# A change to a kernel

A Trainium2 kernel in raw Bass. Each change is traced through the code before it is run; then its result is given, and at the end why.

## The inputs

From the reference program:

~~~python
D_MODEL = 2048
BATCH = 1
SEQ = 256
DEPTH = 1
DEC_BATCH = 8
DEC_SEQ = 8
PAST_LEN = 1024
PAGE_SIZE = 128
N_HEADS = 16
HEAD_DIM = 64
KV_HEADS = 4
NSA_WIDTH = N_HEADS * HEAD_DIM
KV_WIDTH = KV_HEADS * HEAD_DIM
ROT_DIM = HEAD_DIM // 4
ROPE_THETA = 500000.0
L_CMP = 32
STRIDE = 16
CMP_R = L_CMP // STRIDE
CMP_HIDDEN = 128
L_SEL = 64
SEL_RATIO = L_SEL // STRIDE
SEL_INNER = (L_SEL - L_CMP) // STRIDE + 1
TOP_N = 16
WINDOW = 512
WIN_QB = 128
SEL_QB = 32
SGU_WIDTH = D_MODEL // 2
SGU_GROUPS = 8
SGU_GROUP_DIM = SGU_WIDTH // SGU_GROUPS
CHUNK = 128
MIX_WIDTH = NSA_WIDTH + SGU_WIDTH
IN_COLS = NSA_WIDTH + 6 * KV_WIDTH + 3 * N_HEADS + 2 * SGU_WIDTH
N_MEM = 256
MEM_HEADS = 4
MEM_HEAD_DIM = 128
MEM_WIDTH = MEM_HEADS * MEM_HEAD_DIM
N_GROUPS = 4
EXPERTS_PER_GROUP = 4
N_EXPERTS = N_GROUPS * EXPERTS_PER_GROUP
TOP_K_IN_GROUP = 2
EXPERT_FF = 512
EPS = 1e-6
NEG_INF = -1e30
BIG = 1e9
kernel_name = 'nsa_gmlp_hybrid_step'
~~~

The reference program's inputs, by name, type and shape:

~~~text
x_prompt: float32 [1, 256, 2048]
x_sample: float32 [8, 8, 2048]
cache_cmp_k: float32 [1, 80, 128, 4, 64]
cache_cmp_v: float32 [1, 80, 128, 4, 64]
cache_sel_k: float32 [1, 80, 128, 4, 64]
cache_sel_v: float32 [1, 80, 128, 4, 64]
cache_win_k: float32 [1, 8, 512, 4, 64]
cache_win_v: float32 [1, 8, 512, 4, 64]
cache_mem_k: float32 [1, 8, 256, 4, 128]
cache_mem_v: float32 [1, 8, 256, 4, 128]
page_table: int32 [8, 8]
mem_prompt: float32 [1, 256, 2048]
w_in: float32 [1, 2048, 4656]
g_attn_norm: float32 [1, 2048]
pe_cmp_k: float32 [1, 32, 64]
w_cmp_k1: float32 [1, 2048, 128]
w_cmp_k2: float32 [1, 128, 64]
pe_cmp_v: float32 [1, 32, 64]
w_cmp_v1: float32 [1, 2048, 128]
w_cmp_v2: float32 [1, 128, 64]
g_sgu_v: float32 [1, 1024]
w_sgu: float32 [1, 8, 128, 128]
b_sgu: float32 [1, 8, 128]
g_nsa_out: float32 [1, 1024]
g_sgu_out: float32 [1, 1024]
w_out: float32 [1, 2048, 2048]
g_mem_norm: float32 [1, 2048]
g_mem_src: float32 [1, 2048]
w_mem_q: float32 [1, 2048, 512]
w_mem_k: float32 [1, 2048, 512]
w_mem_v: float32 [1, 2048, 512]
w_mem_o: float32 [1, 512, 2048]
g_moe_norm: float32 [1, 2048]
w_router_group: float32 [1, 2048, 4]
w_router_expert: float32 [1, 2048, 16]
w_exp_gate: float32 [1, 16, 2048, 512]
w_exp_up: float32 [1, 16, 2048, 512]
w_exp_down: float32 [1, 16, 512, 2048]
g_final: float32 [2048]
~~~

## The kernel

This version passes the check below. Parts that the changes do not touch are left out, as marked.

~~~python
from contextlib import ExitStack, contextmanager
import concourse.bass as bass
import numpy as np
from concourse import mybir
F32 = mybir.dt.float32
I32 = mybir.dt.int32
ALU = mybir.AluOpType
ACT = mybir.ActivationFunctionType
AX = mybir.AxisListType.X
D = 2048
P = 128
KC = D // P
SEQ = 256
NB = 8
NT = 8
NS = NB * NT
PAST = 1024
PAGE = 128
NPG = PAST // PAGE
NH = 16
HD = 64
NG = 4
NJ = NH // NG
KVW = NG * HD
ROT = 16
STRIDE = 16
CH = 128
NSUB = PAST // STRIDE
NCS = NSUB - 1
NSUBP = SEQ // STRIDE
NCP = NSUBP - 1
STRIDE_ROWS = PAGE // STRIDE
LSEL = 64
NBLK = PAST // LSEL
WIN = 512
# ... lines 36 to 41 stand in the diff
MW = MH * MD
NE = 16
FF = 512
EPS = 1e-6
NEG = -1e30
HUGE = 3e38
SCALE = HD ** -0.5
MSCALE = MD ** -0.5
Q_COLS = 1024
Z_COLS = IN_COLS - Q_COLS
C_KC, C_VC, C_KS, C_VS, C_KW, C_VW, C_G, C_U, C_V = 0, 256, 512, 768, 1024, 1280, 1536, 1584, 2608
TILES = 3
TOK = SEQ + NS
TURNS_MAX = NE + 2 * (SEQ + NS) // NS
BLANK = 1 << 20
def shape_constants():
    p = np.arange(P)
    rows = np.zeros((TILES, P))
    rows[0], rows[1] = p, P + p
    rows[2] = PAST + p % NT
# ... lines 62 to 69 left out
    parts = {
# ... lines 71 to 89 left out
        "first": np.tile(4.0 - np.arange(4), (P, 1)),
        "tile_over": np.tile(np.array([-1.0, NS, 2 * NS, 3 * NS, 4 * NS]), (P, 1)),
        "before": np.tile((np.arange(NE)[None, :] < np.arange(NE)[:, None]).reshape(1, -1) * 1.0, (P, 1)),
# ... lines 93 to 110 left out
        self.sem, self.n, self.turn, self.eng = sem, 0, 0, None
# ... lines 112 to 114 left out
    def link(self, ins):
        self.n += 1
        ins.then_inc(self.sem, 1)
        self.eng.wait_ge(self.sem, self.turn + self.n)
# ... lines 119 to 124 left out
def trunk(nc, A, out, scratch, const_at):
    top = ExitStack()
    with top:
        def sb(scope, name, shape, dt=F32):
            return scope.enter_context(nc.sbuf_tensor(name, shape, dt))
        kept_sems, phase_sems = [], []
        def sem(name, keep=False):
            handle = nc.alloc_semaphore(name=name)
            (kept_sems if keep else phase_sems).append(handle)
            return handle
# ... lines 135 to 138 left out
        bank2 = [top.enter_context(nc.psum_tensor(f"bank2_{i}", [P, 1024], F32)) for i in range(4)]
        bank = [bank2[i // 2][:, 512 * (i % 2):512 * (i % 2) + 512] for i in range(8)]
# ... lines 141 to 143 left out
        const = sb(top, "const", [P, n_const])
        def cst(name, **dims):
            a, n = const_at[name]
# ... lines 147 to 152 stand in the diff
        gain_moe = sb(top, "gain_moe", [P, KC])
        gain_mix = sb(top, "gain_mix", [P, KC])
        mem_scope = top.enter_context(ExitStack())
        mem_kT = mem_scope.enter_context(nc.sbuf_tensor("mem_kT", [P, MH, NMEM], F32, side="right"))
        mem_kv = mem_scope.enter_context(nc.sbuf_tensor("mem_kv", [P, 2, 2 * MW], F32, side="right"))
        window_out = sem("window_out", True)
        w_view = lambda name: A[name][0].rearrange("(p c) n -> p c n", c=KC)
# ... lines 160 to 166 stand in the diff
            pool.indirect_dma_start(out=raw[:, u, :], out_offset=None,
                                    in_=A[("cache_cmp_k", "cache_cmp_v")[u]][0].rearrange("p (n s) g d -> (p n) (s g d)", s=STRIDE),
                                    in_offset=bass.IndirectOffsetOnAxis(ap=cmp_rows[:, i:i + 1], axis=0)).then_inc(raw_loaded[u], 16)
# ... lines 170 to 190 stand in the diff
            x_loaded = [sem(f"x_loaded{r}") for r in range(TILES)]
            wk_loaded = [sem(f"wk_loaded{q}") for q in range(4)]
            first_loaded, gain_loaded, wv_loaded, const_loaded, pages_in, pages_cast, pages_spread = (sem(x) for x in (
                "first_loaded", "gain_loaded", "wv_loaded", "const_loaded", "pages_in", "pages_cast", "pages_spread"))
            squared, scaled, rooted, normed, turned, drained, mem_made, mem_kept = (sem("start_" + x) for x in (
                "squared", "scaled", "rooted", "normed", "turned", "drained", "mem_made", "mem_kept"))
            NORMS = [(mem_x[:, r, :], P, mem_loaded[r], gain_src, hmT[:, :, r * P:(r + 1) * P], hn[:, r, :]) for r in range(2)] \
# ... lines 198 to 200 left out
            with nc.Block() as block:
                @block.sync
                def _(sp):
                    sp.dma_start(mem_x[:, 0, :], A["mem_prompt"][0, 0:P]).then_inc(mem_loaded[0], 16)
                    sp.dma_start(const[:, 0:P], A["const"][:, 0:P]).then_inc(first_loaded, 16)
                    sp.dma_start(gain_src[:, :], A["g_mem_src"][0].rearrange("(p c) -> p c", c=KC)).then_inc(first_loaded, 16)
                    sp.dma_start(mem_x[:, 1, :], A["mem_prompt"][0, P:2 * P]).then_inc(mem_loaded[1], 16)
                    for q in range(4):
                        sp.dma_start(wbuf[0][:, 4 * q:4 * q + 4, :], w_view("w_mem_k")[:, 4 * q:4 * q + 4, :]).then_inc(wk_loaded[q], 16)
                    for r in range(2):
                        sp.dma_start(x0[:, r, :], A["x_prompt"][0, r * P:(r + 1) * P, :]).then_inc(x_loaded[r], 16)
# ... lines 212 to 225 stand in the diff
                    for k, (src, rows, loaded, _, _, to) in enumerate(NORMS):
                        act.wait_ge(loaded, 16)
                        if k >= 3:
                            act.wait_ge(turned, 4 * (k - 2))
                        act.activation(to, src, ACT.Square, accum_out=ms[0:rows, k:k + 1]).then_inc(squared, 1)
                        act.wait_ge(scaled, k + 1)
                        act.activation(ms[0:rows, k:k + 1], ms[0:rows, k:k + 1], ACT.Sqrt).then_inc(rooted, 1)
# ... lines 233 to 236 left out
                def _(dve):
                    own = dve_steps.on(dve)
                    def normalise(k):
                        src, rows, _, _, _, to = NORMS[k]
# ... lines 241 to 246 left out
                    def drain(k):
                        _, rows, _, gain, dst, _ = NORMS[k]
# ... lines 249 to 267 left out
                def _(pe):
                    def turn(k):
                        _, rows, _, _, _, of = NORMS[k]
# ... lines 271 to 298 left out
                    pe.wait_ge(const_loaded, 16 * 5)
                    pe.wait_ge(pages_cast, 1)
                    pe.matmul(bank[7][:, 0:NB // 2], cst("page_of")[0:2 * NPG, :], pages_f[:, :], start=True, stop=True).then_inc(pages_spread, 1)
        Z = sb(attn, "Z", [P, TILES, Z_COLS])
        qT = sb(attn, "qT", [P, 8, TOK])
        qrT = sb(attn, "qrT", [P, 8, TOK])
        kT = sb(attn, "kT", [P, 4, TOK])
# ... lines 306 to 326 stand in the diff
                return P if r < 2 else NS
            def q_jobs(c):
                return [([(j, src[0:tok_rows(r), r, P * j:P * j + P]) for j in range(NJ)], tok_rows(r), dst[:, 4 * c:4 * c + 4, r * P:r * P + tok_rows(r)])
                        for r in range(TILES) for src, dst in ((QQ, qT), (QR, qrT))]
# ... lines 331 to 338 stand in the diff
                        eng.wait_ge(turned, k + 1)
                        copy(dst, bank[3 + 4 * v][:, :].rearrange("p (c r) -> p c r", c=4)[:, :, 0:rows]).then_inc(copied[v], 1)
            with nc.Block() as block:
                @block.sync
                def _(sp):
                    stored = [0]
                    def store(dst, src):
                        stored[0] += 1
                        sp.dma_start(dst, src).then_inc(state_out, 16)
# ... lines 348 to 354 left out
                    def window(kind, col):
                        state(kind, col)
                        for b in range(NB):
# ... lines 358 to 379 stand in the diff
                            for kind, col in (("sel_k", C_KS), ("sel_v", C_VS)):
                                state(kind, col)
                                state_s(kind, col)
# ... lines 383 to 385 left out
                        if done == KC_:
# ... lines 387 to 396 stand in the diff
                    sp.wait_ge(v_ready, TILES)
                    store(out["sgu_v_s"][0].rearrange("b t n -> (b t) n"), Z[0:NS, 2, C_V:C_V + SW])
                    sp.wait_ge(gated, 1)
                    sp.dma_start(scratch["gates"], Z[0:NS, 2, C_G:C_G + 48]).then_inc(gates_stored, 16)
                    sp.wait_ge(state_out, 16 * stored[0])
                @block.gpsimd
# ... lines 403 to 409 stand in the diff
                def _(pe):
# ... lines 411 to 438 stand in the diff
                            for j, src in blocks:
                                mm = pe.transpose(bank[3 + 4 * (k % 2)][:, j * P:j * P + rows], src, ident[0:rows, 0:rows])
                            mm.then_inc(turned, 1)
# ... lines 442 to 448 stand in the diff
                        for u in range(2):
                            for m in range(KC):
                                mm = pe.matmul(bank[7][0:1, P * u:P * u + P], peT[:, u, m:m + 1], w1[:, u, m, :], start=(m == 0), stop=(m == KC - 1))
                        mm.then_inc(pe_summed, 1)
                    def pe_columns():
                        pe.wait_ge(pe_kept, 1)
# ... lines 455 to 508 stand in the diff
                    own = dve_steps.on(dve)
                    cos2 = cst("cos2", to="p (r n) -> p r n", r=TILES)
                    sin2 = cst("sin2", to="p (r n) -> p r n", r=TILES)
                    def rope(x, r, heads):
                        a, b = (t[:, 0:heads * ROT].rearrange("p (h d) -> p h d", d=ROT) for t in (ta, tb))
                        over = lambda v, k: v.unsqueeze(1).to_broadcast([P, heads, k])
                        dve.tensor_tensor(a, x, over(cos2[:, r, :], ROT), ALU.mult)
# ... lines 516 to 547 stand in the diff
                    own.link(dve.reciprocal(vms[:, :], vms[:, :]))
                    dve.wait_ge(vgain_loaded, 16)
                    for r in range(TILES):
                        v = Z[:, r, C_V:C_V + SW]
                        dve.scalar_tensor_tensor(out=v, in0=v, scalar=vms[:, r:r + 1], in1=vgain[:, :],
                                                 op0=ALU.mult, op1=ALU.mult).then_inc(v_ready, 1)
                    dve.wait_ge(pe_turned, 1)
                    dve.tensor_copy(peT[:, :, :], bank[3][:, 0:32].rearrange("p (u m) -> p u m", u=2)).then_inc(pe_copied, 1)
                    dve.wait_ge(pe_summed, 1)
                    for u, row in enumerate((ta, tb)):
                        ins = dve.tensor_copy(row[0:1, :], bank[7][0:1, P * u:P * u + P])
                    ins.then_inc(pe_kept, 1)
# ... lines 560 to 577 left out
        with ExitStack() as scope:
            LEAD = 3
            rawg = sb(scope, "rawg", [P, 2, STRIDE * KVW // 2])
            x_odd = sb(scope, "x_odd", [P, LEAD, 2 * NG * NSUB // 2])
            d_even = sb(scope, "d_even", [P, LEAD, 2 * NG * NSUB // 2])
# ... lines 583 to 589 stand in the diff
            sub_turned, diffs_made, odds_kept = (sem(x) for x in ("sub_turned", "diffs_made", "odds_kept"))
# ... lines 591 to 599 left out
                return bank[4 + u][:, 0:8 * HALF], bank[4 + u][:, 8 * HALF:8 * HALF + 8 * ODD], bank[3 + 3 * u][:, 0:8 * HALF]
# ... lines 601 to 606 stand in the diff
                        sp.dma_start(gates_ht[h * NT:(h + 1) * NT, :, :],
                                     scratch["gates"][:, 3 * h:3 * h + 3].rearrange("(b t) c -> t b c", b=NB)).then_inc(gates_loaded, 16)
                    for u in range(2):
                        src = out[("cmp_k_p", "cmp_v_p")[u]][0, 0].rearrange("(n s) g d -> n (s g d)", s=STRIDE)
                        for v in range(2):
# ... lines 612 to 618 stand in the diff
                    for u in range(2):
                        pool.tensor_tensor(w_both[:, u, :, :], w1[:, u, 0:8, :], w1[:, u, 8:16, :], ALU.add).then_inc(w_summed, 1)
# ... lines 621 to 684 left out
                def regroup(eng, copy, v, turn):
# ... lines 686 to 692 left out
                    half = raw[0:n, u, v * 2048:v * 2048 + 2048]
# ... lines 694 to 726 left out
                def _(dve):
                    def block_part(n):
                        src, dst = ((qT, q_bd), (qrT, qr_bd))[n // 4]
# ... lines 730 to 755 left out
                    def keep(turn):
# ... lines 757 to 759 left out
                        if turn % 2 == 0:
                            n = NCP if prompt else 2 * NCS
                            for h in range(2):
                                rows = slice(64 * h, 64 * h + 64)
                                src = bank[7][rows, 0:NG * n].rearrange("p (c g n) -> p c g n", c=2, g=2)[:, :, h, :]
                                dst = kcT_p[rows, :, :] if prompt else kcT[rows, :, i * n:i * n + n]
# ... lines 766 to 801 left out
                sem("c_" + x) for x in ("scored", "centred", "exp", "prob", "grouped", "turned", "gated"))
# ... lines 803 to 1061 left out
        mix = mix_scope.enter_context(nc.sbuf_tensor("mix", [P, TILES, D], F32, side="right"))
# ... lines 1063 to 1268 left out
                    def take(n):
                        r, c, j = STEPS[n]
                        keys, u = (r + 1) * P, n % 2
                        causal = cst("causal", to="p (r k) -> p r k", r=2)[:, r, 0:keys]
                        dve.wait_ge(scored, n + 1)
                        if n >= 4:
                            dve.wait_ge(turned, G_BEFORE[n - 3])
                        for y in range(4):
                            ins = dve.tensor_tensor_reduce(out=maps[n % 4][:, y, 0:keys], in0=bank2[u][:, :].rearrange("p (y k) -> p y k", y=4)[:, y, 0:keys],
                                                           in1=causal, scale=-SCALE, scalar=HUGE, op0=ALU.add, op1=ALU.min,
                                                           accum_out=stat[:, n % 4, 0, y:y + 1])
                        ins.then_inc(s_taken, 1)
# ... lines 1281 to 1410 left out
        with ExitStack() as scope:
# ... lines 1412 to 1436 left out
            SCORES = [bank2[2][:, :], bank2[3][:, :], bank[3]]
# ... lines 1438 to 1508 left out
                    def product(to, hT, r, chunks, w):
                        for c in range(chunks):
                            if r < 2:
                                mm = pe.matmul(to, hT[:, c, r * P:r * P + P], w(c, slice(0, 512)), start=(c == 0), stop=(c == chunks - 1))
                                continue
                            for h in range(2):
                                mm = pe.matmul(to[64 * h:64 * h + 64, 0:256], hT[:, c, r * P:r * P + NS], w(c, slice(256 * h, 256 * h + 256)),
                                               start=(c == 0), stop=(c == chunks - 1))
                        return mm
# ... lines 1518 to 1824 left out
        with ExitStack() as scope:
            side = lambda scope, name, shape: scope.enter_context(nc.sbuf_tensor(name, shape, F32, side="right"))
            part = side(scope, "part", [P, TILES * P])
            PAIRS = 2 * TILES
# ... lines 1829 to 1940 left out
                    L(dve.tensor_tensor(prior[:, :, :], cst("before", to="p (e f) -> p e f", e=NE),
                                        tiles[:, :].unsqueeze(1).to_broadcast([P, NE, NE]), ALU.mult))
# ... lines 1943 to 1983 left out
            side = lambda name, shape, dt=F32: scope.enter_context(nc.sbuf_tensor(name, shape, dt, side="right"))
# ... lines 1985 to 2172 left out
                    def finish(k):
                        r = ORDER[k]
                        rows = slice(0, P if r < 2 else NS)
                        dve.wait_ge(squared, k + 1)
                        dve.tensor_scalar(ms[rows, r:r + 1], ms[rows, r:r + 1], 1.0 / D, EPS, ALU.mult, ALU.add).then_inc(scaled, 1)
                        dve.wait_ge(rooted, k + 1)
                        own.link(dve.reciprocal(ms[rows, r:r + 1], ms[rows, r:r + 1]))
                        if k == 0:
                            dve.wait_ge(gf_loaded, 16)
                        dve.scalar_tensor_tensor(out=x[rows, r, :], in0=x[rows, r, :], scalar=ms[rows, r:r + 1], in1=gf[rows],
                                                 op0=ALU.mult, op1=ALU.mult).then_inc(ready, 1)
# ... lines 2184 to 2211 left out
    const, const_at = shape_constants()
# ... lines 2213 to 2222 left out
~~~

## The check

Each version is built for the chip and then run in the instruction-level simulator with its race detector on. The run must end, and the outputs must be finite and agree with the reference within bounds. A version can fail by a data race, a semaphore race, a deadlock, NaN or inf, wrong values, a read of memory that it has not written, or a refusal by the build. The simulator fills memory that was never written with NaN and refuses most reads of bytes that still belong to an earlier tile.

## Change 1, to the kernel above

~~~diff
--- before.py
+++ after.py
@@ -36,6 +36,7 @@
 SW = 1024
 SG = 8
 IN_COLS = 4656
+IN_WIDE = 524
 NMEM = 256
 MH = 4
 MD = 128
@@ -147,6 +148,7 @@
             v = const[:, a:a + n]
             return v.rearrange(dims.pop("to"), **dims) if dims else v
         ident = cst("ident")
+        GAP_END = const_at["group"][0]
         gain_attn = sb(top, "gain_attn", [P, KC])
         gain_src = sb(top, "gain_src", [P, KC])
         gain_mem = sb(top, "gain_mem", [P, KC])
@@ -160,7 +162,8 @@
         cmp_rows = sb(top, "cmp_rows", [P, NB // 2], I32)
         attn = top.enter_context(ExitStack())
         raw_scope = top.enter_context(ExitStack())
-        raw = raw_scope.enter_context(nc.sbuf_tensor("raw", [P, 2, STRIDE * KVW], F32, side="right"))
+        raw_wide = raw_scope.enter_context(nc.sbuf_tensor("raw", [P, KC * IN_WIDE], F32, side="right"))
+        raw = raw_wide[:, 0:2 * STRIDE * KVW].rearrange("p (u n) -> p u n", u=2)
         raw_loaded = [sem(f"raw_loaded{u}", True) for u in range(2)]
         def gather_cmp(pool, turn):
             u, i = turn % 2, turn // 2
@@ -170,21 +173,27 @@
         w1_scope = top.enter_context(ExitStack())
         right = lambda name, shape: w1_scope.enter_context(nc.sbuf_tensor(name, shape, F32, side="right"))
         w1 = right("w1", [P, 2, KC, CH])
-        pe_rows, peT, pe_bias = right("pe_rows", [KC, 2, P]), right("peT", [P, 2, KC]), right("pe_bias", [P, 2])
+        pe_rows, peT, pe_bias = right("pe_rows", [P, 2, P]), right("peT", [P, 2, KC]), right("pe_bias", [P, 2])
         w2k, w2v = right("w2k", [P, P]), right("w2v", [P, HD])
         gates_stored = sem("gates_stored", True)
         in_scope = top.enter_context(ExitStack())
         hT = in_scope.enter_context(nc.sbuf_tensor("hT", [P, KC, TOK], F32, side="right"))
         wbuf = [raw[:, :, :].rearrange("p u (c n) -> p (u c) n", n=512),
-                in_scope.enter_context(nc.sbuf_tensor("w_in1", [P, KC, 512], F32, side="right"))]
+                in_scope.enter_context(nc.sbuf_tensor("w_in1", [P, KC * IN_WIDE], F32, side="right"))]
+        w_sum = wbuf[1][:, :].rearrange("p (t c n) -> p t c n", t=4, c=KC // 2)
+        wbuf[1] = wbuf[1][:, 0:KC * 512].rearrange("p (c n) -> p c n", n=512)
         w_in = w_view("w_in")
-        w_in_loaded = sem("w_in_loaded")
+        w_in_loaded = [sem(f"w_in_loaded{v}") for v in range(2)]
+        def load_in(sp, v, a, width):
+            rows = slice(8 * v, 8 * v + 8)
+            sp.dma_start(raw_wide[:, 0:KC * width].rearrange("p (c n) -> p c n", n=width)[:, rows, :],
+                         w_in[:, rows, a:a + width]).then_inc(w_in_loaded[v], 16)
         with ExitStack() as scope:
             mem_x = sb(scope, "mem_x", [P, 2, D])
             x0 = sb(scope, "x0", [P, TILES, D])
             hn = sb(scope, "hn", [P, 3, D])
             hmT = sb(scope, "hmT", [P, KC, NMEM])
-            ms = sb(scope, "start_ms", [P, 5])
+            ms = const[:, P:P + 5]
             pages_T = sb(scope, "pages_T", [2 * NPG, NB // 2], I32)
             pages_f = sb(scope, "pages_f", [2 * NPG, NB // 2])
             mem_loaded = [sem(f"mem_loaded{r}") for r in range(2)]
@@ -212,14 +221,15 @@
                     sp.dma_start(x0[0:NS, 2, :], A["x_sample"].rearrange("b t n -> (b t) n")).then_inc(x_loaded[2], 16)
                     sp.dma_start(gain_attn[:, :], A["g_attn_norm"][0].rearrange("(p c) -> p c", c=KC)).then_inc(gain_loaded, 16)
                     sp.dma_start(wbuf[1][:, :, :], w_view("w_mem_v")).then_inc(wv_loaded, 16)
-                    sp.dma_start(const[:, P:], A["const"][:, P:]).then_inc(const_loaded, 16)
+                    sp.dma_start(const[:, GAP_END:], A["const"][:, GAP_END:]).then_inc(const_loaded, 16)
                     for dst, src in ((gain_mem, "g_mem_norm"), (gain_moe, "g_moe_norm")):
                         sp.dma_start(dst[:, :], A[src][0].rearrange("(p c) -> p c", c=KC)).then_inc(const_loaded, 16)
                     sp.dma_start(gain_mix[0:64, :], A["g_nsa_out"][0].rearrange("(p c) -> p c", c=KC)).then_inc(const_loaded, 16)
                     sp.dma_start(gain_mix[64:128, :], A["g_sgu_out"][0].rearrange("(p c) -> p c", c=KC)).then_inc(const_loaded, 16)
                     sp.dma_start(pages_T[:, :], A["page_table"].rearrange("(i u) n -> (u n) i", u=2), allow_slow_non_contiguous=True).then_inc(pages_in, 16)
                     sp.wait_ge(mem_made, 2)
-                    sp.dma_start(wbuf[0][:, :, :], w_in[:, :, 0:512]).then_inc(w_in_loaded, 16)
+                    for v in range(2):
+                        load_in(sp, v, 0, 512)
                     sp.wait_ge(const_loaded, 16 * 5)
                 @block.scalar
                 def _(act):
@@ -306,21 +316,25 @@
         with ExitStack() as scope:
             QQ, QR = (w1[:, :, :, :].rearrange("p u c n -> p (u c n)")[:, a:a + TILES * 512].rearrange("p (r n) -> p r n", n=512) for a in (0, TILES * 512))
             vgain = sb(scope, "vgain", [P, SW])
-            ta = sb(scope, "rope_a", [P, 128])
-            tb = sb(scope, "rope_b", [P, 128])
-            vjunk = sb(scope, "vjunk", [P, SW])
             vms = sb(scope, "vms", [P, TILES])
-            loaded = [w_in_loaded, sem("w_in_loaded1")]
-            ready = [sem(f"w_in_ready{u}") for u in range(2)]
-            taken_a, taken_d, roped, turned, v_squared, v_scaled, v_rooted, v_ready, gated, vgain_loaded, state_out, blank_q = (sem("w_in_" + x) for x in (
-                "taken_a", "taken_d", "roped", "turned", "v_squared", "v_scaled", "v_rooted", "v_ready", "gated", "vgain_loaded", "state_out", "blank_q"))
+            vjunk = QQ[:, 0:2, :].rearrange("p r n -> p (r n)")
+            gap = const[:, P:GAP_END]
+            ta, tb = gap[:, 0:128], gap[:, 128:256]
+            kept_p1, kept_p5, kept_u2, kept_u3 = (gap[:, a:a + IN_WIDE // 2] for a in range(256, 256 + 2 * IN_WIDE, IN_WIDE // 2))
+            s1 = sb(scope, "x_s1", [P, 2, 4, P])
+            s4 = sb(scope, "x_s4", [P, 2, 4, P])
+            s2 = mem_kv[:, :, 0:MW].rearrange("p v (c n) -> p v c n", n=P)
+            s3 = hT[:, 0:8, P:2 * P].rearrange("p (v c) n -> p v c n", v=2)
+            ready, kept, summed, w_summed, x_summed, k_out = (sem("w_in_" + x) for x in ("ready", "kept", "summed", "w_summed", "x_summed", "k_out"))
+            taken, roped, turned, v_squared, v_scaled, v_rooted, v_ready, gated, vgain_loaded, state_out, blank_q = (sem("w_in_" + x) for x in (
+                "taken", "roped", "turned", "v_squared", "v_scaled", "v_rooted", "v_ready", "gated", "vgain_loaded", "state_out", "blank_q"))
             copied = [sem(f"w_in_copied{v}") for v in range(2)]
             cw_loaded, pe_turned, pe_copied, pe_summed, pe_kept, pe_made = (sem(x) for x in (
                 "cw_loaded", "pe_turned", "pe_copied", "pe_summed", "pe_kept", "pe_made"))
-            GUV = [C_G, C_G + 420, C_G + 840, C_G + 1260, C_G + 1680, Z_COLS]
-            Q0, KS, Q1, KW, KC_, V2, V1, UV, GU, U1 = range(10)
+            GUV = [C_G, C_G + IN_WIDE, C_G + 2 * IN_WIDE, C_G + 3 * IN_WIDE, Z_COLS]
+            Q0, KS, Q1, KW, KC_, V1, UV, GU, U1 = range(9)
             COLS = {Q0: (0, 512), Q1: (512, 512), KS: (Q_COLS + C_KS, 512), KW: (Q_COLS + C_KW, 512), KC_: (Q_COLS + C_KC, 512)}
-            for n, k in ((V2, 4), (V1, 3), (UV, 2), (U1, 1), (GU, 0)):
+            for n, k in ((V1, 3), (UV, 2), (U1, 1), (GU, 0)):
                 COLS[n] = (Q_COLS + GUV[k], GUV[k + 1] - GUV[k])
             NT_IN = len(COLS)
             def tok_rows(r):
@@ -331,8 +345,22 @@
             k_jobs = [([(n, Z[0:tok_rows(r), r, col:col + P]) for n, col in enumerate((C_KS, C_KS + P, C_KW, C_KW + P))], tok_rows(r),
                        kT[:, :, r * P:r * P + tok_rows(r)]) for r in range(TILES)]
             m_jobs = [([(h, mem_kv[:, r, h * MD:(h + 1) * MD]) for h in range(MH)], P, mem_kT[:, :, r * P:(r + 1) * P]) for r in range(2)]
-            JOBS = {KS: m_jobs + q_jobs(0), KW: q_jobs(1), KC_: k_jobs}
-            J_BEFORE = {n: sum(len(JOBS.get(m, ())) for m in range(n)) for n in range(NT_IN + 1)}
+            FIRST = -1
+            JOBS = {FIRST: m_jobs, KS: q_jobs(0), KW: q_jobs(1), KC_: k_jobs}
+            J_BEFORE = {n: sum(len(JOBS.get(m, ())) for m in range(FIRST, n)) for n in range(FIRST, NT_IN + 1)}
+            THIRD, P1, P2, P5, P6, P3, P7, P4 = range(1, 9)
+            K_THIRD, K_P1, K_P5, K_U2, K_U3 = range(1, 6)
+            C11, C12, C22, C21 = range(1, 5)
+            T1, T2, T3, T4 = range(1, 5)
+            made = lambda n, product: 8 * n + product
+            copied_out = lambda n, what: 5 * n + what
+            added = lambda n, what: 4 * n + what
+            def half_of(n, r, h):
+                half = COLS[n][1] // 2
+                if n in (Q0, Q1):
+                    return QQ[0:tok_rows(r), r, :].rearrange("p (j g d) -> p g j d", j=NJ, d=HD)[:, h], lambda v: v.rearrange("p (j d) -> p j d", d=HD)
+                z = COLS[n][0] - Q_COLS + h * half
+                return Z[0:tok_rows(r), r, z:z + half], lambda v: v
             def copy_jobs(eng, copy, v, n):
                 for k, (_, rows, dst) in enumerate(JOBS.get(n, ()), J_BEFORE[n]):
                     if k % 2 == v:
@@ -358,22 +386,23 @@
                             store(out[kind + "_s"][0, b, WIN - NT:WIN].rearrange("t g d -> t (g d)"),
                                   Z[b * NT:(b + 1) * NT, 2, col:col + KVW])
                     def load(n):
-                        a, width = COLS[n]
-                        if n >= 2:
-                            sp.wait_ge(ready[n % 2], TILES * (n // 2))
-                        sp.dma_start(wbuf[n % 2][:, :, 0:width], w_in[:, :, a:a + width]).then_inc(loaded[n % 2], 16)
-                    load(1)
+                        sp.wait_ge(ready, made(n - 1, P1))
+                        sp.wait_ge(w_summed, added(n - 1, T3))
+                        load_in(sp, 0, *COLS[n])
+                        sp.wait_ge(ready, made(n - 1, P3))
+                        sp.wait_ge(w_summed, added(n - 1, T4))
+                        load_in(sp, 1, *COLS[n])
+                    for r in range(2):
+                        sp.dma_start(out["mem_k_p"][0, 0, r * P:(r + 1) * P].rearrange("r h d -> r (h d)"), mem_kv[:, r, 0:MW]).then_inc(k_out, 16)
                     sp.dma_start(vgain[:, :], A["g_sgu_v"][0].partition_broadcast(P)).then_inc(vgain_loaded, 16)
-                    for n, kind in enumerate(("mem_k_p", "mem_v_p")):
-                        for r in range(2):
-                            store(out[kind][0, 0, r * P:(r + 1) * P].rearrange("r h d -> r (h d)"),
-                                  mem_kv[:, r, n * MW:(n + 1) * MW])
-                    for n in range(2, NT_IN):
+                    for r in range(2):
+                        store(out["mem_v_p"][0, 0, r * P:(r + 1) * P].rearrange("r h d -> r (h d)"), mem_kv[:, r, MW:2 * MW])
+                    for n in range(1, NT_IN):
                         load(n)
                         done = n - 2
                         if done in (KS, KW, KC_):
-                            sp.wait_ge(taken_a, done + 1)
-                            sp.wait_ge(taken_d, done + 1)
+                            sp.wait_ge(kept, copied_out(done, K_THIRD))
+                            sp.wait_ge(summed, added(done, C21))
                             if done != KC_:
                                 sp.wait_ge(roped, done + 1)
                         if done == KS:
@@ -387,10 +416,11 @@
                             for kind, col in (("cmp_k", C_KC), ("cmp_v", C_VC)):
                                 state(kind, col)
                                 state_s(kind, col)
-                        if n == V1:
+                        if n == U1:
+                            sp.wait_ge(v_squared, TILES)
                             for u, kind in enumerate("kv"):
                                 sp.dma_start(w1[:, u, :, :], A[f"w_cmp_{kind}1"][0].rearrange("(m p) h -> p m h", p=P)).then_inc(cw_loaded, 16)
-                                sp.dma_start(pe_rows[:, u, :], A[f"pe_cmp_{kind}"][0].rearrange("(m l) d -> m (l d)", m=KC)).then_inc(cw_loaded, 16)
+                                sp.dma_start(pe_rows[0:KC, u, :], A[f"pe_cmp_{kind}"][0].rearrange("(m l) d -> m (l d)", m=KC)).then_inc(cw_loaded, 16)
                             for h in range(2):
                                 sp.dma_start(w2k[:, HD * h:HD * h + HD], A["w_cmp_k2"][0]).then_inc(cw_loaded, 16)
                             sp.dma_start(w2v[:, :], A["w_cmp_v2"][0]).then_inc(cw_loaded, 16)
@@ -403,7 +433,8 @@
                 def _(pool):
                     pool.memset(QQ[NS:P, 2, :], 0.0).then_inc(blank_q, 1)
                     pool.memset(Z[NS:P, 2, :], 0.0).then_inc(blank_q, 1)
-                    pool.wait_ge(ready[0], TILES * (NT_IN // 2))
+                    pool.wait_ge(ready, made(NT_IN - 1, P3))
+                    pool.wait_ge(w_summed, added(NT_IN - 1, T4))
                     for turn in range(2):
                         gather_cmp(pool, turn)
                 @block.tensor
@@ -411,28 +442,47 @@
                     def multiply(n):
                         u, width = n % 2, COLS[n][1]
                         half = width // 2
-                        pe.wait_ge(loaded[u], n // 2 * 16 + 16)
+                        w = raw_wide[:, 0:KC * width].rearrange("p (c n) -> p c n", n=width)
+                        a, b, c_ = (bank[4 * u + k][:, 0:half] for k in range(3))
+                        def product(to, left, right, start=True):
+                            for c in range(8):
+                                mm = pe.matmul(to, left(c), right(c), start=(start and c == 0), stop=(c == 7), skip_group_check=True)
+                            mm.then_inc(ready, 1)
                         if n >= 2:
-                            pe.wait_ge(taken_a, n - 1)
-                            if n - 2 <= KC_:
-                                pe.wait_ge(taken_d, n - 1)
-                        for r in range(TILES):
-                            for c in range(KC):
-                                w = wbuf[u][:, c, 0:width]
-                                if n in (Q0, Q1):
-                                    w = w.rearrange("p (g j d) -> p j g d", g=2, j=NJ)
-                                if r < 2:
-                                    mm = pe.matmul(bank[4 * u + r][:, 0:width], hT[:, c, r * P:(r + 1) * P], w, start=(c == 0), stop=(c == KC - 1))
-                                    continue
-                                for h in range(2):
-                                    part = w[:, 2 * h:2 * h + 2] if n in (Q0, Q1) else w[:, h * half:(h + 1) * half]
-                                    mm = pe.matmul(bank[4 * u + r][64 * h:64 * h + 64, 0:half], hT[:, c, r * P:r * P + NS], part,
-                                                   start=(c == 0), stop=(c == KC - 1))
-                            mm.then_inc(ready[u], 1)
+                            pe.wait_ge(summed, added(n - 2, C12))
+                        for c in range(KC):
+                            if c % 8 == 0:
+                                pe.wait_ge(w_in_loaded[c // 8], 16 * n + 16)
+                            for h in range(2):
+                                mm = pe.matmul(b[64 * h:64 * h + 64, :], hT[:, c, 2 * P:2 * P + NS], w[:, c, h * half:(h + 1) * half],
+                                               start=(c == 0), stop=(c == KC - 1))
+                        mm.then_inc(ready, 1)
+                        if n >= 2:
+                            pe.wait_ge(kept, copied_out(n - 2, K_U3))
+                        product(a, lambda c: hT[:, c, 0:P], lambda c: w[:, c, 0:half])
+                        if n >= 2:
+                            pe.wait_ge(summed, added(n - 2, C21))
+                        product(c_, lambda c: hT[:, 8 + c, 0:P], lambda c: w[:, 8 + c, 0:half])
+                        pe.wait_ge(x_summed, 4)
+                        pe.wait_ge(kept, copied_out(n, K_THIRD))
+                        pe.wait_ge(w_summed, added(n, T1))
+                        product(b, lambda c: s1[:, c // 4, c % 4, :], lambda c: w_sum[:, 0, c, 0:half])
+                        pe.wait_ge(kept, copied_out(n, K_P1))
+                        pe.wait_ge(w_summed, added(n, T2))
+                        product(a, lambda c: s2[:, c // 4, c % 4, :], lambda c: w_sum[:, 1, c, 0:half], start=False)
+                        pe.wait_ge(kept, copied_out(n, K_P5))
+                        product(b, lambda c: s4[:, c // 4, c % 4, :], lambda c: w[:, 8 + c, half:width], start=False)
+                        pe.wait_ge(kept, copied_out(n, K_U2))
+                        pe.wait_ge(w_summed, added(n, T3))
+                        product(a, lambda c: s3[:, c // 4, c % 4, :], lambda c: w_sum[:, 2, c, 0:half], start=False)
+                        pe.wait_ge(summed, added(n, C11))
+                        pe.wait_ge(w_summed, added(n, T4))
+                        product(c_, lambda c: hT[:, 8 + c, P:2 * P], lambda c: w_sum[:, 3, c, 0:half])
                     def turn_blocks(n):
                         for k, (blocks, rows, _) in enumerate(JOBS.get(n, ()), J_BEFORE[n]):
-                            if k == J_BEFORE[n] + (len(m_jobs) if n == KS else 0):
-                                pe.wait_ge(taken_a, n)
+                            if k == J_BEFORE[n] and n != FIRST:
+                                pe.wait_ge(kept, copied_out(n - 1, K_THIRD))
+                                pe.wait_ge(summed, added(n - 1, C21))
                                 pe.wait_ge(roped, n)
                             if k >= 2:
                                 pe.wait_ge(copied[k % 2], k // 2)
@@ -442,7 +492,7 @@
                     def pe_terms():
                         pe.wait_ge(cw_loaded, 16 * 7)
                         for u in range(2):
-                            mm = pe.transpose(bank[3][:, 16 * u:16 * u + KC], pe_rows[:, u, :], ident[0:KC, 0:KC])
+                            mm = pe.transpose(bank[3][:, 16 * u:16 * u + KC], pe_rows[0:KC, u, :], ident[0:KC, 0:KC])
                         mm.then_inc(pe_turned, 1)
                     def pe_sums():
                         pe.wait_ge(pe_copied, 1)
@@ -455,54 +505,67 @@
                         for u, row in enumerate((ta, tb)):
                             mm = pe.matmul(bank[3][:, 64 + u:65 + u], row[0:1, :], cst("ones")[0:1, 0:1], start=True, stop=True)
                         mm.then_inc(pe_made, 1)
+                    turn_blocks(FIRST)
                     for n in range(NT_IN):
                         multiply(n)
                         turn_blocks(n)
-                        if n == UV:
-                            pe_terms()
-                        if n == GU:
-                            pe_sums()
+                    pe_terms()
+                    pe_sums()
                     pe_columns()
                 @block.scalar
                 def _(act):
                     own = act_steps.on(act)
                     act.wait_ge(blank_q, 2)
-                    act.wait_ge(ready[0], 1)
+                    act.wait_ge(ready, 1)
                     for cache, dst in (("cache_win_k", "win_k_s"), ("cache_win_v", "win_v_s")):
                         act.dma_start(out[dst][0, :, 0:WIN - NT].rearrange("b (s t) g d -> b s (t g d)", s=NT),
                                       A[cache][0, :, NT:WIN].rearrange("b (s t) g d -> b s (t g d)", s=NT)).then_inc(window_out, 16)
                     def take(n):
-                        u, (a, width) = n % 2, COLS[n]
-                        z, half = a - Q_COLS, width // 2
-                        for r in (0, 2) if n in (KS, KW, KC_) else range(TILES):
-                            act.wait_ge(ready[u], TILES * (n // 2) + r + 1)
-                            src = bank[4 * u + r]
-                            if n == Q1 and r == 0:
-                                act.wait_ge(turned, J_BEFORE[KS + 1])
-                                act.wait_ge(taken_d, KS + 1)
-                            if n in (Q0, Q1):
-                                dst = QQ[:, r, :]
-                            else:
-                                dst = Z[:, r, z:z + width]
-                            pieces = [(dst, src[:, 0:width])] if r < 2 else [(dst[0:NS, 0:half], src[0:NS, 0:half]), (dst[0:NS, half:width], src[NS:P, 0:half])]
-                            for to, of in pieces:
-                                ins = act.activation(to, of, ACT.Gelu_apprx_tanh) if n > KC_ and n != GU else act.copy(to, of)
-                        ins.then_inc(taken_a, 1)
-                    for n in range(NT_IN):
-                        take(n)
+                        u, width = n % 2, COLS[n][1]
+                        half = width // 2
+                        a, b = (bank[4 * u + k][:, 0:half] for k in range(2))
+                        gelu = n > KC_ and n != GU
+                        act.wait_ge(ready, made(n, THIRD))
+                        if n == Q1:
+                            act.wait_ge(turned, J_BEFORE[KS + 1])
+                            act.wait_ge(roped, KS + 1)
+                        for h in range(2):
+                            to, shaped = half_of(n, 2, h)
+                            of = shaped(b[64 * h:64 * h + 64, :])
+                            ins = act.activation(to, of, ACT.Gelu_apprx_tanh) if gelu else act.copy(to, of)
+                        ins.then_inc(kept, 1)
+                        act.wait_ge(ready, made(n, P1))
+                        if n:
+                            act.wait_ge(summed, added(n - 1, C21))
+                        act.copy(kept_p1[:, 0:half], a).then_inc(kept, 1)
+                        act.wait_ge(ready, made(n, P5))
+                        act.copy(kept_p5[:, 0:half], b).then_inc(kept, 1)
+                        act.wait_ge(ready, made(n, P6))
+                        act.copy(kept_u2[:, 0:half], a).then_inc(kept, 1)
+                        act.wait_ge(ready, made(n, P7))
+                        act.copy(kept_u3[:, 0:half], a).then_inc(kept, 1)
+                    def finish(n):
+                        act.wait_ge(summed, added(n, C21))
+                        if n == GU:
+                            act.activation(Z[:, :, C_U:GUV[1]], Z[:, :, C_U:GUV[1]], ACT.Gelu_apprx_tanh)
+                            act.activation(Z[:, :, C_G:C_G + 48], Z[:, :, C_G:C_G + 48], ACT.Sigmoid).then_inc(gated, 1)
+                            return
+                        z, width = COLS[n][0] - Q_COLS, COLS[n][1]
+                        act.activation(Z[:, 0:2, z:z + width], Z[:, 0:2, z:z + width], ACT.Gelu_apprx_tanh).then_inc(taken, 1)
                         if n == UV:
-                            act.wait_ge(taken_a, n + 1)
+                            act.wait_ge(taken, 2)
                             for r in range(TILES):
                                 if r:
                                     act.wait_ge(v_squared, r)
-                                act.activation(vjunk[:, :], Z[:, r, C_V:C_V + SW], ACT.Square,
+                                act.activation(vjunk, Z[:, r, C_V:C_V + SW], ACT.Square,
                                                accum_out=vms[:, r:r + 1]).then_inc(v_squared, 1)
                             act.wait_ge(v_scaled, 1)
                             act.activation(vms[:, :], vms[:, :], ACT.Sqrt).then_inc(v_rooted, 1)
-                        if n == GU:
-                            act.wait_ge(taken_a, n + 1)
-                            act.activation(Z[:, :, C_U:GUV[1]], Z[:, :, C_U:GUV[1]], ACT.Gelu_apprx_tanh)
-                            act.activation(Z[:, :, C_G:C_G + 48], Z[:, :, C_G:C_G + 48], ACT.Sigmoid).then_inc(gated, 1)
+                    copy_jobs(act, act.copy, 0, FIRST)
+                    for n in range(NT_IN):
+                        take(n)
+                        if n > KC_:
+                            finish(n)
                         copy_jobs(act, act.copy, 0, n)
                 @block.vector
                 def _(dve):
@@ -516,32 +579,81 @@
                         dve.tensor_tensor(b[:, :, 0:8], x[:, :, 8:16], over(sin2[:, r, 0:8], 8), ALU.mult)
                         own.link(dve.tensor_tensor(b[:, :, 8:16], x[:, :, 0:8], over(sin2[:, r, 8:16], 8), ALU.mult))
                         own.link(dve.tensor_tensor(x, a, b, ALU.add))
+                    def sum_tokens():
+                        first = hT[:, 0:8, 0:P].rearrange("p (v c) n -> p v c n", v=2)
+                        second = hT[:, 8:16, 0:P].rearrange("p (v c) n -> p v c n", v=2)
+                        last = hT[:, 8:16, P:2 * P].rearrange("p (v c) n -> p v c n", v=2)
+                        dve.tensor_tensor(s1[:, :, :, :], s3, last, ALU.add).then_inc(x_summed, 1)
+                        dve.wait_ge(x_summed, 1)
+                        dve.tensor_tensor(s3, first, s3, ALU.subtract).then_inc(x_summed, 1)
+                        dve.wait_ge(turned, len(m_jobs))
+                        dve.wait_ge(k_out, 32)
+                        dve.tensor_tensor(s2, s1[:, :, :, :], first, ALU.subtract).then_inc(x_summed, 1)
+                        dve.wait_ge(x_summed, 3)
+                        dve.tensor_tensor(s4[:, :, :, :], second, s2, ALU.subtract).then_inc(x_summed, 1)
+                    def sum_weights(n):
+                        width = COLS[n][1]
+                        half = width // 2
+                        w = raw_wide[:, 0:KC * width].rearrange("p (k c n) -> p k c n", k=2, n=width)
+                        part = lambda k, h: w[:, k, :, h * half:(h + 1) * half]
+                        t = lambda k: w_sum[:, k, :, 0:half]
+                        dve.wait_ge(w_in_loaded[0], 16 * n + 16)
+                        if n:
+                            dve.wait_ge(ready, made(n - 1, P5))
+                        dve.tensor_tensor(t(0), part(0, 1), part(0, 0), ALU.subtract).then_inc(w_summed, 1)
+                        dve.wait_ge(w_in_loaded[1], 16 * n + 16)
+                        if n:
+                            dve.wait_ge(ready, made(n - 1, P6))
+                        dve.wait_ge(w_summed, added(n, T1))
+                        dve.tensor_tensor(t(1), part(1, 1), t(0), ALU.subtract).then_inc(w_summed, 1)
+                        if n:
+                            dve.wait_ge(ready, made(n - 1, P7))
+                        dve.tensor_tensor(t(2), part(1, 1), part(0, 1), ALU.subtract).then_inc(w_summed, 1)
+                        if n:
+                            dve.wait_ge(ready, made(n - 1, P4))
+                        dve.wait_ge(w_summed, added(n, T2))
+                        dve.tensor_tensor(t(3), t(1), part(1, 0), ALU.subtract).then_inc(w_summed, 1)
+                    def add_up(n):
+                        u, half = n % 2, COLS[n][1] // 2
+                        b, c_ = (bank[4 * u + k][:, 0:half] for k in (1, 2))
+                        p1, p5, u2, u3 = (v[:, 0:half] for v in (kept_p1, kept_p5, kept_u2, kept_u3))
+                        def out_to(r, h, x, y, op):
+                            to, shaped = half_of(n, r, h)
+                            return dve.tensor_tensor(to, shaped(x), shaped(y), op).then_inc(summed, 1)
+                        dve.wait_ge(kept, copied_out(n, K_P1))
+                        dve.wait_ge(ready, made(n, P2))
+                        out_to(0, 0, c_, p1, ALU.add)
+                        dve.wait_ge(kept, copied_out(n, K_U2))
+                        dve.wait_ge(ready, made(n, P3))
+                        out_to(0, 1, b, u2, ALU.add)
+                        dve.wait_ge(kept, copied_out(n, K_U3))
+                        out_to(1, 1, u3, p5, ALU.add)
+                        dve.wait_ge(ready, made(n, P4))
+                        out_to(1, 0, u3, c_, ALU.subtract)
                     def take(n):
-                        u, (a, width) = n % 2, COLS[n]
-                        z = a - Q_COLS
+                        dve.wait_ge(kept, copied_out(n, K_THIRD))
+                        dve.wait_ge(summed, added(n, C21))
                         if n in (Q0, Q1):
-                            if n == Q1:
-                                dve.wait_ge(turned, J_BEFORE[KS + 1])
-                            dve.wait_ge(taken_a, n + 1)
-                            dve.tensor_copy(QR[:, :, :], QQ[:, :, :]).then_inc(taken_d, 1)
-                            dve.wait_ge(taken_d, n + 1)
+                            own.link(dve.tensor_copy(QR[:, :, :], QQ[:, :, :]))
                             for r in range(TILES):
                                 rope(QR[:, r, :].rearrange("p (h d) -> p h d", d=HD)[:, :, 0:ROT], r, 2 * NJ)
-                        else:
-                            dve.wait_ge(ready[u], TILES * (n // 2) + 2)
-                            dve.tensor_copy(Z[:, 1, z:z + width], bank[4 * u + 1][:, 0:width]).then_inc(taken_d, 1)
-                            if n == KC_:
-                                return
-                            dve.wait_ge(taken_d, n + 1)
-                            dve.wait_ge(taken_a, n + 1)
+                        elif n != KC_:
+                            z = COLS[n][0] - Q_COLS
                             for r in range(TILES):
                                 rope(Z[:, r, z:z + KVW].rearrange("p (h d) -> p h d", d=HD)[:, :, 0:ROT], r, NG)
                         dve.sem_inc(roped, 1)
                     dve.wait_ge(blank_q, 2)
+                    copy_jobs(dve, dve.tensor_copy, 1, FIRST)
+                    sum_tokens()
                     for n in range(NT_IN):
-                        if n <= KC_:
-                            take(n)
-                        copy_jobs(dve, dve.tensor_copy, 1, n)
+                        sum_weights(n)
+                        if 1 <= n <= KC_ + 1:
+                            take(n - 1)
+                        if n - 1 in JOBS and n - 1 != FIRST:
+                            copy_jobs(dve, dve.tensor_copy, 1, n - 1)
+                        if n == Q1:
+                            dve.wait_ge(turned, J_BEFORE[KS + 1])
+                        add_up(n)
                     dve.wait_ge(v_squared, TILES)
                     dve.tensor_scalar(vms[:, :], vms[:, :], 1.0 / SW, EPS, ALU.mult, ALU.add).then_inc(v_scaled, 1)
                     dve.wait_ge(v_rooted, 1)
@@ -583,7 +695,7 @@
             d_odd = sb(scope, "d_odd", [P, LEAD, 2 * NG * (NSUB // 2 - 1)])
             w_both = sb(scope, "w_both", [P, 2, KC // 2, CH])
             hid = sb(scope, "hid", [P, 504])
-            shared_kept = sb(scope, "shared_kept", [P, 2 * NG * NSUB // 2])
+            shared_kept = pe_rows[:, :, :].rearrange("p u n -> p (u n)")
             pages_loaded, gates_loaded, bd_zero, w_summed = (sem(x) for x in ("pages_loaded", "gates_loaded", "bd_zero", "w_summed"))
             prompt_loaded = [sem(f"prompt_loaded{u}") for u in range(2)]
             regrouped = [sem(f"regrouped{v}") for v in range(2)]
@@ -601,6 +713,7 @@
             with nc.Block() as block:
                 @block.sync
                 def _(sp):
+                    sp.dma_start(const[:, P:GAP_END], A["const"][:, P:GAP_END]).then_inc(pages_loaded, 16)
                     sp.dma_start(pages[:, :], A["page_table"].rearrange("b n -> (b n)").unsqueeze(0)).then_inc(pages_loaded, 16)
                     sp.wait_ge(gates_stored, 16)
                     for h in range(NH):
@@ -612,7 +725,7 @@
                             sp.wait_ge(regrouped[v], NB + u - 1)
                         sp.dma_start(raw[0:NSUBP, u, :], src).then_inc(prompt_loaded[u], 16)
                     sp.wait_ge(gates_loaded, 16 * NH)
-                    sp.wait_ge(pages_loaded, 16)
+                    sp.wait_ge(pages_loaded, 32)
                     first_pages.extend(ids_of(sp, 0))
                 @block.gpsimd
                 def _(pool):
~~~

### Trace

1. Hunks in order.
- `IN_WIDE = 524` is new.
- `GAP_END` is the const column of "group".
- `raw` becomes the first 8192 words of `raw_wide`, [P, 8384].
- `pe_rows` grows to 128 partitions. `w_in1` grows to 8384 words and gains the view `w_sum`. `w_in_loaded` becomes two semaphores. `load_in` is new. `ms` moves into const.
- The second const load skips the gap, and the first `w_in` load is split in halves.
- The input block gets gap buffers, `s1`..`s4`, semaphores `ready`, `kept`, `summed`, `w_summed`, `x_summed`, `k_out`, and nine column groups.
- SP `load(n)` now works in halves with new waits. The `w1` load moves to U1, and the gather wait changes.
- PE `multiply` becomes seven half products plus the third tile. ACT keeps partials. DVE forms operand sums and results.
- The later scope reuses `pe_rows` as `shared_kept` and reloads the gap.

2. Is the algebra right? With A11, A12 in the first tile and A21, A22 in the second: s1 = A21+A22, s3 = A11-A21, s2 = s1-A11, s4 = A12-s2. The weight sums are t0 = B12-B11, t1 = B22-t0, t2 = B22-B12, t3 = t1-B21. Bank a holds P1, then P1+P6, then +P7. Bank b holds P5, then P5+P3. `out_to(0, 0, c_, p1)` gives P1+P2, `out_to(0, 1, b, u2)` gives C12, `u3 + p5` gives C22 and `u3 - c_` gives C21. All four match the Winograd form.

3. Do the Q columns land rightly? Half h of w holds group h as (j d). `half_of` views QQ as (j g d) and picks group h, so each 256-column half fills the right slots. This closes.

4. Are the counts consistent? PE increments `ready` in the order THIRD, P1, P2, P5, P6, P3, P7, P4, which matches `range(1, 9)`. ACT increments `kept` five times a trip. DVE increments `summed` and `w_summed` four times each a trip. `x_summed` reaches 4. The constants agree.

5. Does the first trip run? PE turns the two m_jobs without a copy wait. ACT takes k=0 and DVE k=1. `sum_tokens` waits `turned` 2 and `k_out` 32, and both are supplied by earlier work. PE n=0 does THIRD, P1, P2 and then waits `x_summed` 4, `kept` 1 and `w_summed` 1. DVE makes all four sums for n=0 with no `ready` wait. PE P4(0) waits `summed` 1, which needs K_P1 and P2. No cycle is present. For n=1, DVE `sum_weights(1)` waits `w_in_loaded[0]` 32. SP issues that load after `ready` 2 and `w_summed` 3, and T3(0) is already unconditional. This closes.

6. Does the trip at KS=1 block? `turn_blocks(1)` needs `roped` 1, which DVE gives in `take(0)` only after `add_up(0)`. DVE reaches that call after `sum_weights(1)`, whose `ready` waits are on `made(0, ...)`. PE then transposes six jobs of four blocks each. DVE copies its share at n=2 after `sum_weights(2)`, which needs `made(1, P4)`, already issued before `turn_blocks(1)`. ACT copies its share after `take(1)`. This closes.

7. PSUM banks: may PE write a bank while it is read?
- P5 on b waits K_THIRD.
- P6 on a waits K_P1.
- P3 on b waits K_P5.
- P7 on a waits K_U2.
- P4 on c_ waits C11.
- Two trips later THIRD waits C12, P1 waits K_U3 and P2 waits C21.

Transposes use banks 3 and 7, which the products avoid. The Trainium skill asks for ordering by bank × quadrant, and these waits give it.

8. SBUF partials: `kept_p1` of trip n waits `summed, added(n - 1, C21)`, and the other copies follow it on ACT. `w_sum` slots wait P5, P6, P7 and P4 of the previous trip, each PE's reader of that slot. `s2` overwrites mem_kv's K half after its transposes (`turned` 2) and the stores (`k_out` 32). `s3` overwrites A21 after `x_summed` 1, and `s1` has read it by then. All close.

9. Weight halves in `raw_wide`: does half 0 of trip n touch only half 0 of trip n-1? The SP lines are
`sp.wait_ge(ready, made(n - 1, P1))`, `sp.wait_ge(w_summed, added(n - 1, T3))`, `load_in(sp, 0, *COLS[n])`.
The view is packed at the new trip's width: `raw_wide[:, 0:KC * width].rearrange(... n=width)[:, rows, :]`. For trips 1 to 4 both widths are 512, so half 0 is words 0..4095 and half 1 starts at 4096. The half-0 readers P1, T1 and T3 are covered, and THIRD precedes P1.

10. Trip 5: Z_COLS = 4656-1024 = 3632, and GUV = 1536, 2060, 2584, 3108, 3632, so V1 has width 524. `load_in(sp, 0, 2608 + 1524, 524)` was guessed for the source; corrected, the source starts at 1024+3108 = 4132. Its destination is words 0..4191. Trip 4 (KC_) has width 512, so its row 8 occupies words 4096..4607. The new half-0 load overwrites row 8, columns 0..95, of trip 4's weights, which belong to B21.

11. Who still reads those 96 words? T4 of trip 4 does: `dve.tensor_tensor(t(3), t(1), part(1, 0), ALU.subtract)` reads rows 8..15, columns 0..255. It increments `w_summed` to 4·4+4 = 20, while the load waits only for 19, which is T3. P2 of trip 4 also reads `w[:, 8 + c, 0:half]`, making `ready` 35, while the load waits only for 34.

12. Could another wait order them? Before `load(5)`, SP has run `load(4)`, which waits only on trip-3 events, and done=2 adds nothing. T4(4) waits for `made(3, P4)` and `added(4, T2)`, neither of which involves the load. SP's wait for `added(4, T4)` comes only after the half-0 DMA, before half 1. DVE issue order gives SP no completion of T4 once the count is 19. So a DMA write of words 4096..4191 and a DVE read of the same words are unordered on every schedule. The later loads are 524 onto 524 and align again.

13. Remaining places. `vjunk` lies over QQ, whose transposes end before KC_, and the `w1` load waits `v_squared, TILES`. The gather waits P3 and T4 of the last trip; P7 and P4 read `w_sum` and hT, so this closes. The gap needs 256+4·262 = 1304 columns, and the layout of const between "ident" and "group" is left out. `page_of`, `cos2`, `sin2` and `ones` must lie outside it, which cannot be tested here. The SBUF total cannot be formed.

14. The certain fault is the width change from 512 to 524: half 0 of V1's weights is written over the first words of KC_'s half 1 while T4, and possibly P2, may still read them. The const layout and space are only unseen. The forecast is a data race in SBUF, met at the load for trip 5. Damaged values would be its consequence, but the detector meets the unordered pair first.

Verdict before the run: it fails with a data race (chance of passing: 4 in 100).

### Result

The version failed with a data race.

~~~text
RaceCondition: Single-core race (core 0)
WRITE(raw) without proper synchronization with prior op READ(raw) which is PE instruction #594, but this WRITE is only synchronized with PE instructions through #593. The current op is SDMA packets on HWDGE queue of SP (qSPDynamicHW) engines 0,1,2,3,4,5,6,7,8,9,10,11,12,13,14,15 (#40 on engine 0).
Prior Instruction I-1048 :  PE Matmult wait:S[w_in_summed]>=12 out=[dt.float32@bank2_1_set:[[1024, 128], [1, 256]]] in=[dt.float32@raw_set+4096:[[8384, 128], [1, 256]], dt.float32@hT_set+2560:[[5120, 128], [1, 128]]] start_tensor_calc=True stop_tensor_calc=False tile_size=(128, 128) tile_position=(0, 0) 
Current Instruction I-443 :  SP DMACopy wait:S[w_in_w_summed]>=19 out=[dt.float32@raw_set:[[8384, 128], [524, 8], [1, 524]]] in=[dt.float32@in_w_in_set+4132:[[74496, 128], [4656, 8], [1, 524]]] queue=qSPDynamicHW mode=Copy oob_is_err=True cce_op=AluOpType.bypass single_packet=False ant_dge_precooked=True  update:S[w_in_loaded0]+=16
~~~

## Trying a fix

Steps 10 and 11 found it: PE #594 (`w_in_summed>=12`, `raw_set+4096`) is P2 of trip 4; the `>=19` DMA is V1's half 0. Hidden behind it, ACT waits `v_scaled` in `finish(UV)`, while DVE reaches it only after `add_up(U1)`, which needs later ACT copies.

~~~diff
--- before.py
+++ after.py
@@ -187,5 +187,5 @@
         def load_in(sp, v, a, width):
             rows = slice(8 * v, 8 * v + 8)
-            sp.dma_start(raw_wide[:, 0:KC * width].rearrange("p (c n) -> p c n", n=width)[:, rows, :],
+            sp.dma_start(raw_wide[:, :].rearrange("p (c n) -> p c n", n=IN_WIDE)[:, rows, 0:width],
                          w_in[:, rows, a:a + width]).then_inc(w_in_loaded[v], 16)
         with ExitStack() as scope:
@@ -443,5 +443,5 @@
                         u, width = n % 2, COLS[n][1]
                         half = width // 2
-                        w = raw_wide[:, 0:KC * width].rearrange("p (c n) -> p c n", n=width)
+                        w = raw_wide[:, :].rearrange("p (c n) -> p c n", n=IN_WIDE)
                         a, b, c_ = (bank[4 * u + k][:, 0:half] for k in range(3))
                         def product(to, left, right, start=True):
@@ -560,6 +560,4 @@
                                 act.activation(vjunk, Z[:, r, C_V:C_V + SW], ACT.Square,
                                                accum_out=vms[:, r:r + 1]).then_inc(v_squared, 1)
-                            act.wait_ge(v_scaled, 1)
-                            act.activation(vms[:, :], vms[:, :], ACT.Sqrt).then_inc(v_rooted, 1)
                     copy_jobs(act, act.copy, 0, FIRST)
                     for n in range(NT_IN):
@@ -568,4 +566,6 @@
                             finish(n)
                         copy_jobs(act, act.copy, 0, n)
+                    act.wait_ge(v_scaled, 1)
+                    act.activation(vms[:, :], vms[:, :], ACT.Sqrt).then_inc(v_rooted, 1)
                 @block.vector
                 def _(dve):
@@ -595,5 +595,5 @@
                         width = COLS[n][1]
                         half = width // 2
-                        w = raw_wide[:, 0:KC * width].rearrange("p (k c n) -> p k c n", k=2, n=width)
+                        w = raw_wide[:, :].rearrange("p (k c n) -> p k c n", k=2, n=IN_WIDE)
                         part = lambda k, h: w[:, k, :, h * half:(h + 1) * half]
                         t = lambda k: w_sum[:, k, :, 0:half]
~~~

A fixed row pitch of IN_WIDE puts half 1 at word 4192 in every trip, so the existing waits cover each half; `raw_wide` already holds 8384 words. Moving the Sqrt after ACT's loop lets DVE finish `add_up` for GU and U1 before `v_scaled`, with `v_squared` still posted at UV. No count changes. The unseen const layout, and left-out readers of the gap before its reload, remain the main risk. Chance of passing: 77 in 100.

The patched version passed the check.

The pass confirms both changes together: no race, no deadlock, values within bounds, and a const layout that holds in the simulator; the patched version was not run on a chip. The pitch cures the overlap and keeps the early half loads. It gives up only the packed rows in 512-wide trips. The moved Sqrt was not run alone, so its deadlock rests on the code. No other printed place needs the pitch.

## Why change 1 failed

A write must be ordered after every earlier reader of its bytes. Counts taken for the readers of one half are sure to cover the next load only on the words that this half held in the earlier trip; where the load reaches past them, it must be ordered after the readers of those words too. Before the change, one load brought in all the weights of a trip and, from trip 2 on, waited through `ready` for all the products that read that buffer two trips earlier, so the width did not matter.

The second fault has its own rule: a wait must not stand ahead of work that its signal depends on. In `finish(UV)`, ACT waits for `v_scaled` before `take(GU)`. DVE posts `v_scaled` after its loop, and `add_up(GU)` in that loop already waits for `kept` from `take(GU)`. Neither can move. Before the change, DVE's trips took nothing after KC_, so it reached `v_scaled` without ACT's later copies. This rests on the printed code; no run showed it.

A chip is exposed to the race as well: the Trainium skill's architecture page says that engines run independently and calls unsynchronised access to the same memory a real hazard. Whether the timing there would corrupt values was not tried.

The trace in hindsight. The forecast of a data race at the load for trip 5 was right, and steps 10 and 11 decided it. Step 14 hedges without need in "while T4, and possibly P2": step 11's own counts leave P2 unordered as surely as T4, and P2 is in the reported pair. Step 10 calls 4132 a correction, but 2608 + 1524 is also 4132, so nothing changed. The trace missed the deadlock by the code: steps 5 and 6 follow the order of the early trips, and no step follows ACT through `finish(UV)`. Step 13's doubts rested on left-out lines. The failing version already reached simulation, so space did not stop it, and the patched version's pass bears out the const layout under the check.

To carry over. When a buffer loaded in halves is packed at a width that varies by trip, compute where each half ends at the new width and starts at the old one, and check the load's waits against every reader of the overlap. When an engine takes on work in later trips, check also that no engine it now depends on waits inside those trips for a signal posted after them.
